# A change to a kernel

A Trainium2 kernel in raw Bass. Each change is traced through the code before it is run; then its result is given, and at the end why.

## The inputs

From the reference program:

~~~python
D_MODEL = 1024
BATCH = 1
SEQ = 128
DEPTH = 2
DEC_BATCH = 1
DEC_SEQ = 256
PAST_LEN = 128
GRID_W = 64
N_A_LAYERS = (DEPTH + 1) // 2
N_C_LAYERS = DEPTH // 2
MIX_W = D_MODEL
A_W = MIX_W // 2
HD_A = 64
H_A = A_W // HD_A
W_LORA = 64
A_LORA = 64
G_LORA = 128
A_COLS = 3 * A_W + 2 * W_LORA + 2 * A_LORA + G_LORA
B_W = MIX_W - A_W
H_B = 4
GD_B = B_W // H_B
CHUNK = 128
AB_COLS = A_COLS + 2 * B_W
CONV_W = 31
CONV_HALF = CONV_W // 2
N_KEYS = 128
N_EXPERTS = N_KEYS * N_KEYS
PEER_HEADS = 8
PEER_TOPK = 16
D_QUERY = 256
D_HALF = D_QUERY // 2
PEER_BLOCK = 128
EPS = 1e-6
LN_EPS = 1e-5
GN_EPS = 64e-5
kernel_name = 'hybrid_rwkv7_gmlp_conformer_peer_dit_step'
~~~

The reference program's inputs, by name, type and shape:

~~~text
x_prompt: float32 [1, 128, 1024]
x_sample: float32 [1, 256, 1024]
state_rwkv: float32 [1, 1, 2, 8, 64, 64]
c: float32 [1, 1024]
c_ctx: float32 [1024]
w_mod: float32 [2, 1024, 6144]
b_mod: float32 [2, 6144]
norm1: float32 [2, 1024]
norm2: float32 [2, 1024]
norm_f: float32 [1024]
w_in_ab: float32 [1, 1024, 2944]
mu_a: float32 [1, 1920]
w0: float32 [1, 2, 512]
w2: float32 [1, 2, 64, 512]
a0: float32 [1, 2, 512]
a2: float32 [1, 2, 64, 512]
g2: float32 [1, 128, 512]
k_k: float32 [1, 512]
k_a: float32 [1, 512]
r_k: float32 [1, 512]
lnx_g: float32 [1, 512]
lnx_b: float32 [1, 512]
lnv_g: float32 [1, 512]
lnv_b: float32 [1, 512]
w_s: float32 [1, 4, 128, 128]
b_s: float32 [1, 4, 128]
w_out_ab: float32 [1, 1024, 1024]
w_pw1: float32 [1, 1024, 2048]
b_pw1: float32 [1, 2048]
conv_k: float32 [1, 31, 1024]
conv_b: float32 [1, 1024]
lnc_g: float32 [1, 1024]
lnc_b: float32 [1, 1024]
w_pw2: float32 [1, 1024, 1024]
b_pw2: float32 [1, 1024]
w_query: float32 [2, 1024, 2048]
sub_keys: float32 [2, 2, 128, 128]
expert_u: float32 [2, 16384, 1024]
expert_v: float32 [2, 16384, 1024]
~~~

## The kernel

This version passes the check below. Parts that the changes do not touch are left out, as marked.

~~~python
from contextlib import ExitStack
import numpy as np
import concourse.bass as bass
from concourse import mybir
P = 128
D = 1024
DC = D // P
T_CTX, T_LAT = 128, 256
T = T_CTX + T_LAT
GROUPS = ((0, T_CTX), (T_CTX, T))
A_W = 512
HEAD = 64
NP_ = A_W // P
A_CH = 15
IN_CH = 23
CHUNK = 64
NCH = T // CHUNK
TS = T + 1
LAT0 = T_CTX + 1
CONV_W, HALO = 31, 15
ROW = 64
NROW = T // ROW
ROWP = ROW + 2 * HALO
DVE_TAPS = 19
POOL_TAPS = CONV_W - DVE_TAPS
TAP_STEP, TAP_ROUND = 4, 4
NK = 128
RING = 4
SPLIT = 4
IN_SPLIT = 3
QT = 4
JQ = NK // QT
GRP = T // JQ
SEQ_TILES = 16 + NK * 2
ALU = mybir.AluOpType
ACT = mybir.ActivationFunctionType
AX = mybir.AxisListType.X
F32 = mybir.dt.float32
F32R = mybir.dt.float32r
BF16 = mybir.dt.bfloat16
U32 = mybir.dt.uint32
EPS, LN_EPS, GN_EPS = 1e-6, 1e-5, 64e-5
DECAY = float(np.exp(-0.5))
LOWEST = -3.4e38
SMALL = [
# ... lines 46 to 49 left out
MIXER = [
# ... lines 51 to 56 left out
def offsets(entries):
    at, out = 0, {}
    for name, n in entries:
        out[name] = (at, n)
        at += n
    return out, at
SM, NSMALL = offsets(SMALL)
MX, NMIXER = offsets(MIXER)
STREAM = [("mod%d" % _k, DC) for _k in range(6)] + [("in", IN_CH), ("mod6", DC), ("mod7", DC), ("mod8", DC),
                                                ("mod9", DC), ("out", 8), ("peer0", SEQ_TILES), ("pw1", 16),
                                                ("mod10", DC), ("mod11", DC), ("pw2", 8), ("peer1", SEQ_TILES)]
POS, _at = {}, 0
for _part, _n in STREAM:
    POS[_part] = _at
    _at += _n
N_DENSE0 = POS["peer0"]
N_DENSE = POS["peer1"] - SEQ_TILES
T_Q0, T_PW1, T_Q1 = N_DENSE0, N_DENSE0 + 16, N_DENSE + 16
EARLY = 2
def dense(n):
    return n + 1 - (SEQ_TILES if n >= POS["pw1"] else 0)
START = [("q", j) for j in range(16)] + [("u", j) for j in range(JQ)]
N_START = len(START)
PHASES = (
# ... lines 81 to 86 left out
def val(i, a, b):
    return i * a + b
class Steps:
    def __init__(self, eng, sem):
        self.eng, self.sem, self.n = eng, sem, 0
    def mark(self, ins):
        self.n += 1
        ins.then_inc(self.sem, 1)
    def settle(self):
        self.eng.wait_ge(self.sem, self.n)
    def link(self, ins):
        self.mark(ins)
        self.settle()
def tcol(c):
    return c * CHUNK + (1 if c * CHUNK >= T_CTX else 0)
SEG = ((0, 0, T_CTX), (T_CTX, LAT0, T_LAT))
SCAN = (
# ... lines 104 to 106 left out
MOD_COL = 448
PARTS = ((0, 0), (0, 1), (1, 0))
LEVELS = (2, 4, 8, 16, 32)
def pair_jobs(d):
    jobs = [("LT", "V"), ("LAK", "V"), ("MRB", "V"), ("MRK", "V")]
    if d == 0:
        jobs.append(("VTOK", "A"))
    jobs.append(("D0", "V"))
    for n in LEVELS:
        jobs.append(("F%d" % n, "A"))
        jobs.append(("GT%d" % n, "V"))
        if n != LEVELS[-1]:
            jobs.append(("TR%d" % n, "A"))
    jobs += [("BTOK", "A"), ("KTOK", "A")]
    return [(name, g, e) for name, e in jobs for g in range(3)]
def scan_jobs(d):
    out = []
    for s in range(4):
        out += [("X", s, "A"), ("U", s, "A"), ("S", s, "V"), ("Y", s, "V")]
    return out
RW_JOBS = []
for _d in range(2):
    RW_JOBS += [(_d,) + j for j in pair_jobs(_d)] + [(_d,) + j for j in scan_jobs(_d)]
RW_AT = {j[:3]: i for i, j in enumerate(RW_JOBS)}
RW_EV = []
# ... lines 132 to 135 left out
def build_trunk(nc, x_t, small_d, mixer_d, w_tiles, e_u, e_v, y_t, s_new):
    ctx = ExitStack()
    with ctx:
        def sb(name, cols, dt=F32):
            return ctx.enter_context(nc.sbuf_tensor(name, [P, cols], dt))
        def sem(name):
            return ctx.enter_context(nc.semaphore(name))
        x_sb = sb("x_sb", DC * T)
        x3 = x_sb[:, :].rearrange("p (c t) -> p c t", t=T)
        ring = sb("ring", RING * D)
        small = sb("small", NSMALL)
        modv = sb("modv", 192)
        scale = sb("scale", 2 * 2 * 16)
        silc = sb("silc", 16)
        epsb = sb("epsb", 4)
        IN_AT = 20032
        MROW = 2 * D
        ARENA = 44096 - NMIXER - DC * T - 4
        with ExitStack() as mixers:
            h_sb = mixers.enter_context(nc.sbuf_tensor("h_sb", [P, DC * T + 4], F32))
            smallm = mixers.enter_context(nc.sbuf_tensor("smallm", [P, NMIXER], F32))
            arena = mixers.enter_context(nc.sbuf_tensor("arena", [P, ARENA], F32))
        with ExitStack() as parts:
            parts.enter_context(nc.sbuf_tensor("before_parts", [P, DC * T + 4 + NMIXER + IN_AT], F32))
            in_split = parts.enter_context(nc.sbuf_tensor("in_split", [P, IN_SPLIT * 2 * D], F32R))
            in_h = parts.enter_context(nc.sbuf_tensor("in_h", [P, 2 * DC * T], F32R))
        assert IN_AT + IN_SPLIT * 2 * D + 2 * DC * T <= ARENA - MROW
        in_hp = in_h[:, :].rearrange("p (x c t) -> p x c t", x=2, t=T)
        h3 = h_sb[:, 0:DC * T].rearrange("p (c t) -> p c t", t=T)
        split = sb("split", SPLIT * 2 * D, F32R)
        h_parts = sb("h_parts", 2 * DC * T, F32R)
        hp4 = h_parts[:, :].rearrange("p (x c t) -> p x c t", x=2, t=T)
        coef_parts = sb("coef_parts", 2 * 2 * T, F32R)
        cp4 = coef_parts[:, :].rearrange("p (s x t) -> p s x t", s=2, t=T)
        routes_t = sb("routes_t", 2 * T)
        gate_t = sb("gate_t", 3 * T, BF16)
        hot_i = sb("hot_i", 2 * GRP * P, BF16)
        hot_j = sb("hot_j", GRP * JQ, BF16)
        hot_g = sb("hot_g", GRP * 3 * JQ, BF16)
        gate_sum = sb("gate_sum", GRP // 2 * JQ)
        QW = JQ * T
        gated = sb("gated", 2 * QW)
        bank = [ctx.enter_context(nc.psum_tensor("bank%d" % i, [P, 512], F32)) for i in range(8)]
        def sm(name, a=0, b=None):
            buf, at = (small, SM) if name in SM else (smallm, MX)
            o, n = at[name]
            return buf[:, o + a:o + (n if b is None else b)]
        def ar(o, n):
            assert o + n <= ARENA, (o, n)
            return arena[:, o:o + n]
# ... lines 186 to 188 left out
        s_small = sem("small_landed")
# ... lines 190 to 192 left out
        hi_ready = sem("tile_rounded")
        lo_ready = sem("tile_rest_ready")
# ... lines 195 to 210 left out
        pool_init = sem("pool_init")
        a_step = sem("act_step")
        v_step = sem("dve_step")
# ... lines 214 to 266 left out
        oh_ready = sem("one_hots_ready")
# ... lines 268 to 278 left out
        ZP = o
        zp = ar(o, A_CH * (TS + 2)).rearrange("p (c t) -> p c t", t=TS + 2)
        GM = ZP + A_CH * (TS + 2)
# ... lines 282 to 290 left out
        def take(n):
            nonlocal o
            r = ar(o, n)
            o += n
            return r
        def c4(a):
            return a.rearrange("p (c t) -> p c t", t=TS)
# ... lines 298 to 316 left out
        CO = DC * NROW * ROWP
# ... lines 318 to 320 left out
        lroot = ar(CO + 9216 + T, T)
        lrstd = ar(CO + 9216 + 2 * T, T)
        glug = ar(CO + 9216 + 3 * T, 2 * T).rearrange("p (c t) -> p c t", t=T)
        pw2t = ar(CO + 9216 + 5 * T, 2 * T).rearrange("p (c t) -> p c t", t=T)
        prod = ar(CO + 9216 + 7 * T, 2 * POOL_TAPS * T).rearrange("p (s w t) -> p s w t", s=2, t=T)
        buf4 = gated[:, :].rearrange("p (w j t) -> p w j t", w=2, t=T)
        oh_i = hot_i[:, :].rearrange("p (s t i) -> p s t i", s=2, i=P)
        oh_j = hot_j[:, :].rearrange("p (t j) -> p t j", j=JQ)
        oh_g = hot_g[:, :].rearrange("p (t y j) -> p t y j", t=GRP, y=3)
        routeT = routes_t[:, :].rearrange("p (k t) -> p k t", t=T)
        gateT = gate_t[:, :].rearrange("p (y t) -> p y t", t=T)
        gate_rest = hot_i[:, 0:2 * T].bitcast(F32)
        psq = gated[:, 0:3072].rearrange("p (c t) -> p c t", t=T)
        ph = gated[:, 3072:6144].rearrange("p (c t) -> p c t", t=T)
        fsq = gated[:, QW:QW + 3072].rearrange("p (c t) -> p c t", t=T)
# ... lines 336 to 339 left out
        def take(n):
            nonlocal o
            r = gated[:, o:o + n]
            o += n
            assert o <= 2 * QW
            return r
# ... lines 346 to 366 left out
        def norm_bufs(which):
            return ((sq3, h3, root, rstd), (psq, ph, proot, prstd), (fsq, ph, proot, prstd))[which]
        def row(a, m):
            return a[:, m, :].rearrange("p (r t) -> p r t", t=ROW)
        block = ctx.enter_context(nc.Block())
        @block.sync
        def _(sp):
            def put(n, src, free, count):
                if free is not None:
                    sp.wait_ge(free, count)
                sl = n % RING
                sp.dma_start(ring[:, sl * D:(sl + 1) * D], src).then_inc(w_land[sl], 16)
            def load(n, src):
                m = n - RING
                if m < 0:
                    put(n, src, None, 0)
                elif m < N_DENSE0:
                    put(n, src, dense_used, dense(m))
                elif m < POS["pw1"]:
                    put(n, src, lo_ready, m - N_DENSE0 + 1)
                elif m < POS["peer1"]:
                    put(n, src, dense_used, dense(m))
                else:
                    put(n, src, lo_ready, SEQ_TILES + m - POS["peer1"] + 1)
            def experts(l, wq):
# ... lines 392 to 395 left out
                for first, uq, vq, _ in PHASES:
                    kinds = [(e_u, uq)] * (uq is not None) + [(e_v, vq)] * (vq is not None)
                    steps = 4 // len(kinds)
                    with sp.Fori(0, JQ // steps) as it:
                        for k in range(4):
                            src, q = kinds[k % len(kinds)]
                            j = val(it, steps, q * JQ + k // len(kinds))
                            put(base + first + k, src[l, bass.ds(j, 1), :, :].rearrange("o i d -> (o i) d"),
                                lo_ready, val(it, 4, E0 + first + k - RING + 1))
            sp.dma_start(small[:, :], small_d).then_inc(s_small, 16)
            xd = x_t.rearrange("(c p) t -> p c t", p=P)
            half = NMIXER // 2
# ... lines 408 to 429 left out
        def _(pool):
            pool.memset(zp[:, :, 0:1], 0.0).then_inc(pool_init, 1)
            pool.memset(zp[:, :, T_CTX + 1:T_CTX + 2], 0.0).then_inc(pool_init, 1)
            pool.memset(zp[:, :, TS + 1:TS + 2], 0.0).then_inc(pool_init, 1)
            pool.memset(epsb[:, 0:1], EPS).then_inc(pool_init, 1)
            pool.memset(epsb[:, 1:2], LN_EPS).then_inc(pool_init, 1)
            pool.memset(epsb[:, 2:3], GN_EPS).then_inc(pool_init, 1)
            def rests(l):
                n0, e0 = POS["peer%d" % l], SEQ_TILES * l
                def rest(k, i=0):
                    r, p_ = (n0 + k) % RING, (e0 + k) % SPLIT
                    pool.wait_ge(hi_ready, val(i, 4, e0 + k + 1))
                    pool.tensor_tensor(split[:, (2 * p_ + 1) * D:(2 * p_ + 2) * D], ring[:, r * D:(r + 1) * D],
                                       split[:, 2 * p_ * D:(2 * p_ + 1) * D].bitcast(F32), ALU.subtract)\
                        .then_inc(lo_ready, 1)
                rest(0)
                for c in range(DC):
                    pool.wait_ge(hi_h, DC * l + c + 1)
                    pool.tensor_tensor(hp4[:, 1, c], ph[:, c], hp4[:, 0, c].bitcast(F32), ALU.subtract)\
                        .then_inc(lo_h, 1)
                for k in range(1, 4):
                    rest(k)
                with pool.Fori(0, SEQ_TILES // 4 - 1) as it:
                    for k in range(4, 8):
                        rest(k, it)
            for m in range(IN_CH):
                if m == 1:
                    for c in range(DC):
                        pool.wait_ge(in_h_hi, c + 1)
                        pool.tensor_tensor(in_hp[:, 1, c], h3[:, c], in_hp[:, 0, c].bitcast(F32), ALU.subtract)\
                            .then_inc(in_h_lo, 1)
                r, o = (POS["in"] + m) % RING * D, m % IN_SPLIT * 2 * D
                pool.wait_ge(in_hi, m + 1)
                pool.tensor_tensor(in_split[:, o + D:o + 2 * D], ring[:, r:r + D], in_split[:, o:o + D].bitcast(F32),
                                   ALU.subtract).then_inc(in_lo, 1)
            rests(0)
            pool.wait_ge(h_ready, 24)
            pool.memset(zc[:, :, :, :], 0.0).then_inc(pool_init, 1)
            for m in range(DC):
                pool.wait_ge(prod_ready, POOL_TAPS * (m + 1))
                pr = prod[:, m % 2]
                q = POOL_TAPS // 4
                pool.tensor_tensor(pr[:, 0:2 * q], pr[:, 0:2 * q], pr[:, 2 * q:4 * q], ALU.add).then_inc(pool_tap, 1)
                pool.wait_ge(pool_tap, 4 * m + 1)
                pool.tensor_tensor(pr[:, 0:q], pr[:, 0:q], pr[:, q:2 * q], ALU.add).then_inc(pool_tap, 1)
                pool.wait_ge(pool_tap, 4 * m + 2)
                pool.tensor_tensor(pr[:, 0], pr[:, 0], pr[:, 1], ALU.add).then_inc(pool_tap, 1)
                pool.wait_ge(pool_tap, 4 * m + 3)
                pool.tensor_tensor(acq[:, m, :], pr[:, 0], pr[:, 2], ALU.add).then_inc(pool_tap, 1)
            rests(1)
        @block.scalar
        def _(act):
            st = Steps(act, a_step)
            norm_n = [0]
            def mod_evac(k):
                act.wait_ge(dense_used, dense(POS["mod%d" % k] + 7))
                if k >= 2:
                    act.wait_ge(row_mm, k - 1)
                for hf in range(2):
                    ins = act.activation(mrow[:, (k % 2) * D + hf * 512:(k % 2) * D + (hf + 1) * 512],
                                         bank[2 * (k % 2) + hf][0:2, :], ACT.Copy)
                ins.then_inc(row_ready, 1)
            def round_tile(l, e, it=None):
                n = POS["peer%d" % l] + e
                r, p_ = n % RING, (SEQ_TILES * l + e) % SPLIT
                i = 0 if it is None else it
                act.wait_ge(w_land[r], val(i, 16, 16 * (n // RING + 1)))
                act.wait_ge(tile_used, val(i, 4, SEQ_TILES * l + e + 1))
                act.activation(split[:, 2 * p_ * D:(2 * p_ + 1) * D], ring[:, r * D:(r + 1) * D], ACT.Copy)\
                   .then_inc(hi_ready, 1)
            def in_round(m):
                n = POS["in"] + m
                act.wait_ge(w_land[n % RING], 16 * (n // RING + 1))
                o = m % IN_SPLIT * 2 * D
                act.activation(in_split[:, o:o + D], ring[:, n % RING * D:(n % RING + 1) * D], ACT.Copy)\
                   .then_inc(in_hi, 1)
# ... lines 506 to 537 left out
            act.sem_inc(gelu_done, 2)
            act.wait_ge(s_small, 16)
            act.activation(silc[:, :], sm("cvec"), ACT.Silu).then_inc(silc_ready, 1)
            act.wait_ge(pool_init, 6)
# ... lines 542 to 545 left out
            for m in range(IN_CH):
                act.wait_ge(dense_used, dense(POS["in"] + m))
                if m + IN_SPLIT < IN_CH:
                    in_round(m + IN_SPLIT)
# ... lines 550 to 624 left out
            def peer_act(l):
# ... lines 626 to 628 left out
                for e, (kind, j) in enumerate(START):
                    act.wait_ge(tile_used, E0 + e + 1 + SPLIT)
                    if kind == "q":
                        if j >= 2:
# ... lines 633 to 646 left out
                for first, uq, vq, gq_ in PHASES:
# ... lines 648 to 650 left out
                    def coef_hi(i, s):
                        v = val(i, steps, V0 + vq * JQ + s)
                        sl = s % 2
                        act.activation(cp4[:, sl, 0, :],
                                       buf4[:, vq % 2, bass.ds(val(i, steps, s), 1), :].rearrange("p o t -> p (o t)"),
                                       ACT.Copy).then_inc(chi, 1)
                    def body(i, last):
                        for s in range(steps):
                            e = first + w * s
                            if uq is not None:
                                act.wait_ge(tile_used, val(i, 4, E0 + e + 1 + SPLIT))
                                if vq is not None:
                                    act.wait_ge(clo, val(i, steps, V0 + vq * JQ + s + 1))
                                round_tile(l, e + SPLIT, it=i)
                                ub = 6 if vq is not None else (6, 5)[s % 2]
                                act.activation(buf4[:, uq % 2, bass.ds(val(i, steps, s), 1), :]
                                               .rearrange("p o t -> p (o t)"), bank[ub][:, 0:T], ACT.Gelu)\
                                   .then_inc(gelu_done, 1)
                                e += 1
                            if vq is not None:
                                if not (last and s == steps - 1):
                                    coef_hi(i, s + 1)
                                if not (last and vq == QT - 1):
                                    act.wait_ge(tile_used, val(i, 4, E0 + e + 1 + SPLIT))
                                    round_tile(l, e + SPLIT, it=i)
                                else:
                                    act.wait_ge(tile_used, val(i, 4, E0 + e + 1 + SPLIT))
# ... lines 678 to 688 left out
            def scores(l, j):
                act.wait_ge(s_mm, 16 * l + j + 1)
                if 16 * l + j >= 2:
                    act.wait_ge(s_free, 16 * l + j - 1)
                act.activation(sc_sb[:, j % 2, :, :], bank[2 + j % 2][:, 0:T].rearrange("p (b k) -> p b k", k=P),
                               ACT.Copy).then_inc(s_evac, 1)
# ... lines 695 to 736 left out
        def _(pe):
            norm_n = [0]
            def landed(n):
                pe.wait_ge(w_land[n % RING], 16 * (n // RING + 1))
            def wt(n, c):
                o = (n % RING) * D + c * P
                return ring[:, o:o + P]
            def norm_pe(which=0):
                sq3 = norm_bufs(which)[0]
                u = norm_n[0]
                norm_n[0] += 1
                for c in range(DC):
                    pe.wait_ge(sq_ready, DC * u + c + 1)
                    mm = pe.matmul(bank[0][:, 0:T], sm("mean_d"), sq3[:, c, :], start=(c == 0), stop=(c == DC - 1))
                mm.then_inc(ss_ready, 1)
            def linear(n, out, rhs, ready=None, before=0):
                landed(n)
                for c in range(DC):
                    if ready is not None:
                        pe.wait_ge(ready, before + c + 1)
                    mm = pe.matmul(out, wt(n, c), rhs[c], start=(c == 0), stop=(c == DC - 1))
                mm.then_inc(dense_used, 1)
# ... lines 759 to 763 left out
            def mod_rows(k):
                if k >= 2:
                    pe.wait_ge(row_ready, k - 1)
                for c in range(DC):
                    n = POS["mod%d" % k] + c
                    landed(n)
                    for hf in range(2):
                        o = (n % RING) * D + hf * 512
                        mm = pe.matmul(bank[2 * (k % 2) + hf][0:2, :], sil[:, c, :], ring[:, o:o + 512],
                                       start=(c == 0), stop=(c == DC - 1))
                    mm.then_inc(dense_used, 1)
            def mod_turn(k):
                pe.wait_ge(row_ready, k + 1)
                if k >= 1:
                    pe.wait_ge(mod_added, k)
                for c in range(8):
                    o = MOD_COL + 2 * c
                    mm = pe.matmul(bank[7][:, o:o + 2], mrow[:, (k % 2) * D + c * P:(k % 2) * D + (c + 1) * P],
                                   sm("ident", 0, 2)[0:2], start=True, stop=True)
                mm.then_inc(row_mm, 1)
# ... lines 784 to 829 left out
            for p in range(4):
                pe.matmul(bank[p][:, 0:TS], sm("head_sum"), tmp2[:, p, :], start=True, stop=True).then_inc(kk_ss, 1)
            mod_turn(6)
            mod_turn(7)
            pe.wait_ge(mod_added, 8)
            def H(hp):
                return slice(hp * 64, hp * 64 + 64)
            for d in range(2):
# ... lines 838 to 843 left out
                for p in range(4):
                    pe.matmul(bank[p][:, 0:TS], sm("w2", p * P, (p + 1) * P)[q], th[q], start=True, stop=True)\
                      .then_inc(lw_mm, 1)
                    pe.matmul(bank[4 + p][:, 0:TS], sm("a2", p * P, (p + 1) * P)[q], zs[q, 13, :], start=True,
                              stop=True).then_inc(lw_mm, 1)
                pe.wait_ge(lw_ev, 8 * d + 8)
                mod_rows(8 + d)
# ... lines 851 to 861 left out
                    def unit(a, w, hp):
                        return a[H(hp), g * 512 + w * 64:g * 512 + w * 64 + 64]
                    def tok(a, w, hp):
                        c0 = tcol(2 * g + w // 4)
                        return a[H(hp), w % 4, c0:c0 + 64]
# ... lines 867 to 880 left out
                                    def un(a):
                                        return a[hh, g3 * 512 + w * 64:g3 * 512 + w * 64 + 64]
# ... lines 883 to 949 left out
            for p in range(4):
                pe.matmul(bank[p][:, 0:TS], sm("head_mean"), ysum[:, p, :], start=True, stop=True).then_inc(st_mm, 1)
            pe.wait_ge(act_ready, 8)
            for p in range(4):
# ... lines 954 to 956 left out
            for p in range(4):
                pe.matmul(bank[p][:, 0:TS], sm("head_sum"), tmp0[:, p, :], start=True, stop=True).then_inc(kk_ss, 1)
            pe.wait_ge(st_rt, 8)
            for p in range(4):
# ... lines 961 to 980 left out
            def peer_pe(l):
                E0, U0, V0, M0 = SEQ_TILES * l, NK * l, NK * l, NK * l
                def part(e, x, a, b):
                    o = (2 * ((E0 + e) % SPLIT) + x) * D
                    return split[:, o + a:o + b]
                def product(e, out, chunks):
                    for c in chunks:
                        for x, y in PARTS:
                            mm = pe.matmul(out, part(e, x, c * P, (c + 1) * P), hp4[:, y, c, :],
                                           start=(c == 0 and x == 0 and y == 0), stop=(c == DC - 1 and x == 1))
                    return mm
                def score(j):
                    c = j % 2
                    pe.wait_ge(q_evac, 16 * l + j + 1)
                    if 16 * l + j >= 2:
                        pe.wait_ge(s_evac, 16 * l + j - 1)
                    for b in range(3):
                        mm = pe.matmul(bank[2 + j % 2][:, b * P:(b + 1) * P], q_sb[:, j % 2, b * P:(b + 1) * P],
                                       sm("sk", (2 * l + c) * P, (2 * l + c + 1) * P), start=True, stop=True)
                    mm.then_inc(s_mm, 1)
                for e, (kind, j) in enumerate(START):
                    pe.wait_ge(lo_ready, E0 + e + 1)
                    if e == 0:
                        for c in range(DC - 1):
# ... lines 1005 to 1013 left out
                    else:
                        pe.wait_ge(gelu_done, U0 + j + 1)
                        product(e, bank[6 + j % 2][:, 0:T], range(DC)).then_inc(tile_used, 1)
                    if 1 <= e <= 16:
# ... lines 1018 to 1023 left out
                for first, uq, vq, gq_ in PHASES:
# ... lines 1025 to 1027 left out
                    if vq == 0:
                        pe.wait_ge(gelu_done, U0 + 2 * JQ + 2)
                        pe.wait_ge(mult_done, M0 + JQ + 2)
                        for b in range(6):
                            pe.matmul(bank[b][:, :], sm("zeros"), x_sb[:, 0:512], start=True, stop=True)
                    def tokens(i, s):
                        gb = 7 if (vq is not None) else (7, 4)[s % 2]
                        pe.wait_ge(mult_done, val(i, steps, M0 + gq_ * JQ + s + (2 if vq is not None else 1)))
                        pe.wait_ge(oh_ready, val(i, 2 * steps, 2 * (M0 + gq_ * JQ + s + 1)))
                        for x in range(GRP):
                            for y in range(3):
                                mm = pe.matmul(bank[gb][:, x * JQ:(x + 1) * JQ], oh_i[:, s % 2, x, :],
                                               oh_g[:, x, y, :], start=(y == 0), stop=(y == 2))
                        mm.then_inc(tok_mm, 1)
                    def half_tokens(i, s, h):
                        g = M0 + gq_ * JQ + s
                        if h == 0:
                            pe.wait_ge(mult_done, val(i, steps, g + 2))
                            pe.wait_ge(oh_ready, val(i, 2 * steps, 2 * (g + 1)))
                        else:
                            pe.wait_ge(half_done, val(i, steps, H0 + s + 1))
                        for x in range(GRP // 2):
                            o, t = x * 2 * JQ, h * GRP // 2 + x
                            pe.matmul(bank[7][:, o:o + 2 * JQ], oh_i[:, s % 2, t, :],
                                      oh_g[:, t, 0:2, :].rearrange("p y j -> p (y j)"), start=True, stop=False)
                            mm = pe.matmul(bank[7][:, o:o + JQ], oh_i[:, s % 2, t, :], oh_g[:, t, 2, :],
                                           start=False, stop=True)
                        mm.then_inc(tok_mm if h else half_mm, 1)
                    def values(e, sl):
                        for b in range(3):
                            for hf in range(2):
                                for x, y in PARTS:
                                    mm = pe.matmul(bank[2 * b + hf][:, :], cp4[:, sl, x, b * P:(b + 1) * P],
                                                   part(e, y, hf * 512, (hf + 1) * 512), start=False, stop=True,
                                                   skip_group_check=True)
                        mm.then_inc(tile_used, 1)
                    def body(i):
                        for s in range(steps):
                            e = first + w * s
                            ub = 6 if vq is not None else (6, 5)[s % 2]
                            if uq is not None:
                                pe.wait_ge(lo_ready, val(i, 4, E0 + e + 1))
                                pe.wait_ge(gelu_done, val(i, steps, U0 + uq * JQ + s + (2 if vq is not None else 1)))
                                product(e, bank[ub][:, 0:T], range(DC)).then_inc(tile_used, 1)
                                if w == 2:
                                    half_tokens(i, s, 0)
                                e += 1
                            if vq is not None:
                                pe.wait_ge(lo_ready, val(i, 4, E0 + e + 1))
                                pe.wait_ge(clo, val(i, steps, V0 + vq * JQ + s + 1))
                                values(e, s % 2)
                            if w == 2:
                                half_tokens(i, s, 1)
                            elif gq_ is not None:
                                tokens(i, s)
# ... lines 1083 to 1096 left out
            def mean(c):
                pe.wait_ge(conv_done, c + 1)
                return pe.matmul(bank[4][:, 0:T], sm("mean_d"), acc[:, c, :], start=(c == 0), stop=(c == DC - 1))
# ... lines 1100 to 1128 left out
            norm_pe(2)
        @block.vector
        def _(dve):
            st = Steps(dve, v_step)
            norm_n = [0]
            dve.sem_inc(mult_done, 2)
            def bc(ap, shape):
                return ap.to_broadcast(shape)
            def norm_dve(l, which):
                sq3, h3, root, rstd = norm_bufs(which)
                final = which == 2
                u = norm_n[0]
                norm_n[0] += 1
                dve.wait_ge(rt_ready, u + 1)
                st.link(dve.reciprocal(rstd, root))
                if final:
                    for c in range(DC):
                        dve.scalar_tensor_tensor(h3[:, c, :], x3[:, c, :], sm("norm_f", c, c + 1), rstd,
                                                 ALU.mult, ALU.mult).then_inc(y_ready, 1)
                    return
                dve.wait_ge(mod_ready, 2 * l + which + 1)
                a, b = GROUPS[0]
                first = st.n
                for c in range(DC + 1):
                    if c < DC:
                        st.mark(dve.tensor_tensor(sq3[:, c, :], x3[:, c, :], rstd, ALU.mult))
                    if c >= 1:
                        dve.wait_ge(v_step, first + c)
                        dve.tensor_scalar(h3[:, c - 1, a:b], sq3[:, c - 1, a:b], scale5[:, l, which, c - 1, 0:1],
                                          mod4[:, l, 24 * which + c - 1, 0:1], ALU.mult, ALU.add)\
                           .then_inc(xn_ready, 1)
# ... lines 1160 to 1186 left out
            for g in range(4):
                dve.wait_ge(st_mm, g + 1)
                dve.tensor_tensor(gc[:, g, :], gv[:, g, :], bank[g][:, 0:T], ALU.subtract).then_inc(st_in, 1)
            for g in range(4):
                dve.wait_ge(st_rt, g + 1)
# ... lines 1192 to 1209 left out
            for d in range(2):
# ... lines 1211 to 1216 left out
                dve.wait_ge(lw_sum, 2 * d + 2)
                dve.tensor_tensor(tmp1, tmp3, tmp1, ALU.subtract).then_inc(lw_sum, 1)
                st.mark(dve.scalar_tensor_tensor(bt_, nkk, -1.0, tmp2, ALU.mult, ALU.mult))
                st.settle()
# ... lines 1221 to 1246 left out
                def band(lev):
                    o = (d * 6 + lev) * 64
                    return sm("bands", o, o + 64).unsqueeze(1).to_broadcast([P, 8, 64])
# ... lines 1250 to 1255 left out
                    def grp(a):
                        return a[:, g * 512:(g + 1) * 512].rearrange("p (w t) -> p w t", t=64)
# ... lines 1258 to 1337 left out
            def residual(l, gate, c, src, done):
                for g, (a, b) in enumerate(GROUPS):
                    ins = dve.scalar_tensor_tensor(x3[:, c, a:b], src[:, a:b], mod4[:, l, gate + c, g:g + 1],
                                                   x3[:, c, a:b], ALU.mult, ALU.add)
                    if done is not None:
                        ins.then_inc(done, 1)
                return ins
            for m in range(8):
                dve.wait_ge(dense_used, dense(POS["out"] + m))
                residual(0, 16, m, bank[m], None).then_inc(res_done, 1)
            dve.wait_ge(res_done, 8)
# ... lines 1349 to 1368 left out
            def peer_dve(l):
# ... lines 1370 to 1411 left out
                dve.tensor_tensor(routes[:, 2].rearrange("p b (h k) -> p b h k", k=16), ge,
                                  gsum.to_broadcast([P, 3, 8, 16]), ALU.mult).then_inc(route, 1)
                dve.wait_ge(route_e, 3 * l + 3)
                st.link(dve.tensor_tensor(gate_rest, bank[4][:, 0:T], gateT[:, 0, :], ALU.subtract))
                st.link(dve.tensor_copy(gateT[:, 1, :], gate_rest))
                st.link(dve.tensor_tensor(gate_rest, gate_rest, gateT[:, 1, :], ALU.subtract))
                st.link(dve.tensor_copy(gateT[:, 2, :], gate_rest))
                V0, M0, U0 = NK * l, NK * l, NK * l
                for first, uq, vq, gq_ in PHASES:
                    w = 2 if uq is not None and vq is not None else 1
                    steps = 4 // w
                    H0 = 2 * JQ * l + JQ * (vq or 0)
                    n = JQ // steps
                    def hots(i, s):
                        g = M0 + gq_ * JQ + s
                        t = bass.ds(val(i, steps * GRP, s * GRP), GRP)
                        dve.wait_ge(tok_mm, val(i, steps, g + 1))
                        dve.tensor_tensor(oh_i[:, s % 2], sm("iota").unsqueeze(1).to_broadcast([P, GRP, P]),
                                          routeT[:, 0, t].unsqueeze(2).to_broadcast([P, GRP, P]), ALU.is_equal)\
                           .then_inc(oh_ready, 1)
                        dve.wait_ge(oh_ready, val(i, 2 * steps, 2 * g + 1))
                        dve.tensor_tensor(oh_j, sm("iota", gq_ * JQ, (gq_ + 1) * JQ).unsqueeze(1)
                                          .to_broadcast([P, GRP, JQ]),
                                          routeT[:, 1, t].unsqueeze(2).to_broadcast([P, GRP, JQ]), ALU.is_equal)\
                           .then_inc(col_ready, 1)
                    def gated_cols(i, s):
                        t = bass.ds(val(i, steps * GRP, s * GRP), GRP)
                        dve.wait_ge(col_ready, val(i, steps, M0 + gq_ * JQ + s + 1))
                        dve.tensor_tensor(oh_g, oh_j.unsqueeze(2).to_broadcast([P, GRP, 3, JQ]),
                                          gateT[:, :, t].rearrange("p y t -> p t y").unsqueeze(3)
                                          .to_broadcast([P, GRP, 3, JQ]), ALU.mult).then_inc(oh_ready, 1)
                    def coef_lo(i, s):
                        sl = s % 2
                        dve.wait_ge(chi, val(i, steps, V0 + vq * JQ + s + 1))
                        dve.tensor_tensor(cp4[:, sl, 1, :],
                                          buf4[:, vq % 2, bass.ds(val(i, steps, s), 1), :]
                                          .rearrange("p o t -> p (o t)"),
                                          cp4[:, sl, 0, :].bitcast(F32), ALU.subtract).then_inc(clo, 1)
                    def gate_half(i, s, h):
                        n = val(i, steps, H0 + s + 1)
                        if h == 0:
                            dve.wait_ge(half_mm, n)
                        else:
                            dve.wait_ge(tok_mm, val(i, steps, M0 + gq_ * JQ + s + 3))
                        cols = bank[7][:, 0:GRP * JQ].rearrange("p (t y j) -> p j t y", y=2, j=JQ)
                        total = gate_sum[:, :].rearrange("p (j t) -> p j t", j=JQ)
                        dst = buf4[:, gq_ % 2, :, bass.ds(val(i, steps * GRP, s * GRP + h * GRP // 2), GRP // 2)]
                        dve.tensor_reduce(total, cols, AX, ALU.add).then_inc(sum_ready, 1)
                        dve.wait_ge(sum_ready, val(i, 2 * steps, 2 * H0 + 2 * s + h + 1))
                        dve.tensor_tensor(dst, total, dst, ALU.mult).then_inc(mult_done if h else half_done, 1)
                    def body(i, last):
                        for s in range(steps):
                            end = last and s == steps - 1
                            if gq_ is not None and not end:
                                hots(i, s + 1)
                            if vq is not None and not end:
                                coef_lo(i, s + 1)
                            if w == 2:
                                gate_half(i, s, 0)
                                gate_half(i, s, 1)
                                if not end:
                                    gated_cols(i, s + 1)
                                continue
                            if gq_ is not None:
                                gb = 7 if (vq is not None) else (7, 4)[s % 2]
                                dve.wait_ge(tok_mm, val(i, steps, M0 + gq_ * JQ + s + 3))
                                dst = buf4[:, gq_ % 2, :, bass.ds(val(i, steps * GRP, s * GRP), GRP)]
                                dve.tensor_tensor(dst, bank[gb][:, 0:JQ * GRP].rearrange("p (t j) -> p j t", j=JQ),
                                                  dst, ALU.mult).then_inc(mult_done, 1)
                                if not end:
                                    gated_cols(i, s + 1)
                    if vq is not None:
                        coef_lo(0, 0)
                    if gq_ is not None:
                        dve.wait_ge(gelu_done, U0 + (gq_ + 1) * JQ + 2)
                        hots(0, 0)
                        gated_cols(0, 0)
                    with dve.Fori(0, n - 1) as it:
# ... lines 1490 to 1498 left out
            def conv(m, i, t):
                out = row((acc, accs)[t % 2], m)
                dve.wait_ge(conv_tap, val(i, TAP_ROUND, m * DVE_TAPS + t - 1))
                dve.scalar_tensor_tensor(out, zc[:, m, :, bass.ds(val(i, TAP_ROUND, t), ROW)],
                                         small[:, bass.ds(val(i, DC * TAP_ROUND, SM["conv_k"][0] + DC * t + m), 1)],
                                         out, ALU.mult, ALU.add).then_inc(conv_tap, 1)
            def conv_join(m):
                dve.wait_ge(pool_tap, 4 * (m + 1))
                dve.wait_ge(conv_tap, DVE_TAPS * (m + 1))
                st.link(dve.tensor_tensor(acc[:, m, :], acc[:, m, :], accs[:, m, :], ALU.add))
                dve.tensor_tensor(acc[:, m, :], acc[:, m, :], acq[:, m, :], ALU.add).then_inc(conv_done, 1)
# ... lines 1510 to 1529 left out
            for c in range(DC):
                dve.tensor_tensor(accs[:, c, :], acc[:, c, :], bank[4][:, 0:T], ALU.subtract).then_inc(st_in, 1)
            dve.wait_ge(st_in, 13)
            dve.wait_ge(st_rt, 9)
# ... lines 1534 to 1546 left out
def _constants():
# ... lines 1548 to 1554 left out
    c["iota"] = np.tile(np.arange(P), (P, 1))
# ... lines 1556 to 1571 left out
    c["keep"] = np.tile(keep.reshape(1, -1), (P, 1))
# ... lines 1573 to 1575 left out
def _cols(v):
    return v.reshape(-1, P).T
def _tiles(w):
    n = w.shape[1] // P
    return w.reshape(DC, P, n, P).transpose(2, 1, 0, 3).reshape(n, P, D)
def kernel(**inputs):
# ... lines 1582 to 1584 left out
    sm = _constants()
# ... lines 1586 to 1594 left out
        sm[k] = _cols(a[k][0])
# ... lines 1596 to 1614 left out
            _tiles(a["w_query"][0]), pw1, mod[1][32:48], _tiles(a["w_pw2"][0]),
            _tiles(a["w_query"][1])], 0)
    e_u = np.ascontiguousarray(a["expert_u"].reshape(2, NK, NK, DC, P).transpose(0, 2, 4, 3, 1)).reshape(2, NK, P, D)
    x_t = np.ascontiguousarray(cc([a["x_prompt"][0], a["x_sample"][0]], 0).T)
    arrays = {"x_t": x_t, "small": small, "mixer": mixer, "w_tiles": w, "e_u": e_u,
              "e_v": a["expert_v"].reshape(2, NK, NK, D)}
    nc = _bacc.Bacc("TRN2", target_bir_lowering=False, num_devices=1)
    ap = {k: nc.dram_tensor("in_" + k, v.shape, F32, kind="ExternalInput").ap() for k, v in arrays.items()}
    y_t = nc.dram_tensor("y_t", (D, T), F32, kind="ExternalOutput").ap()
    s_new = nc.dram_tensor("s_new", (2, NP_, P, HEAD), F32, kind="ExternalOutput").ap()
    build_trunk(nc, ap["x_t"], ap["small"], ap["mixer"], ap["w_tiles"], ap["e_u"],
                ap["e_v"].rearrange("l i j d -> l j i d"), y_t, s_new)
    r = _run(nc, [{"in_" + k: v for k, v in arrays.items()}], core_ids=[0]).results[0]
# ... lines 1628 to 1631 left out
~~~

## The check

Each version is built for the chip and then run in the instruction-level simulator with its race detector on. The run must end, and the outputs must be finite and agree with the reference within bounds. A version can fail by a data race, a semaphore race, a deadlock, NaN or inf, wrong values, a read of memory that it has not written, or a refusal by the build. The simulator fills memory that was never written with NaN and refuses most reads of bytes that still belong to an earlier tile.

## Change 1, to the kernel above

~~~diff
--- before.py
+++ after.py
@@ -32,6 +32,7 @@
 JQ = NK // QT
 GRP = T // JQ
 SEQ_TILES = 16 + NK * 2
+POOL_TILES = 16 + JQ + SPLIT
 ALU = mybir.AluOpType
 ACT = mybir.ActivationFunctionType
 AX = mybir.AxisListType.X
@@ -148,6 +149,7 @@
         scale = sb("scale", 2 * 2 * 16)
         silc = sb("silc", 16)
         epsb = sb("epsb", 4)
+        iota_rep = sb("iota_rep", P * GRP, BF16)
         IN_AT = 20032
         MROW = 2 * D
         ARENA = 44096 - NMIXER - DC * T - 4
@@ -167,7 +169,7 @@
         hp4 = h_parts[:, :].rearrange("p (x c t) -> p x c t", x=2, t=T)
         coef_parts = sb("coef_parts", 2 * 2 * T, F32R)
         cp4 = coef_parts[:, :].rearrange("p (s x t) -> p s x t", s=2, t=T)
-        routes_t = sb("routes_t", 2 * T)
+        routes_t = sb("routes_t", 2 * T, BF16)
         gate_t = sb("gate_t", 3 * T, BF16)
         hot_i = sb("hot_i", 2 * GRP * P, BF16)
         hot_j = sb("hot_j", GRP * JQ, BF16)
@@ -324,9 +326,10 @@
         pw2t = ar(CO + 9216 + 5 * T, 2 * T).rearrange("p (c t) -> p c t", t=T)
         prod = ar(CO + 9216 + 7 * T, 2 * POOL_TAPS * T).rearrange("p (s w t) -> p s w t", s=2, t=T)
         buf4 = gated[:, :].rearrange("p (w j t) -> p w j t", w=2, t=T)
-        oh_i = hot_i[:, :].rearrange("p (s t i) -> p s t i", s=2, i=P)
-        oh_j = hot_j[:, :].rearrange("p (t j) -> p t j", j=JQ)
-        oh_g = hot_g[:, :].rearrange("p (t y j) -> p t y j", t=GRP, y=3)
+        oh_i = hot_i[:, :].rearrange("p (s i t) -> p s i t", s=2, t=GRP)
+        oh_j = hot_j[:, :].rearrange("p (j t) -> p j t", t=GRP)
+        oh_g = hot_g[:, :].rearrange("p (y j t) -> p y j t", t=GRP, y=3)
+        iota3 = iota_rep[:, :].rearrange("p (i t) -> p i t", t=GRP)
         routeT = routes_t[:, :].rearrange("p (k t) -> p k t", t=T)
         gateT = gate_t[:, :].rearrange("p (y t) -> p y t", t=T)
         gate_rest = hot_i[:, 0:2 * T].bitcast(F32)
@@ -449,7 +452,7 @@
                         .then_inc(lo_h, 1)
                 for k in range(1, 4):
                     rest(k)
-                with pool.Fori(0, SEQ_TILES // 4 - 1) as it:
+                with pool.Fori(0, POOL_TILES // 4 - 1) as it:
                     for k in range(4, 8):
                         rest(k, it)
             for m in range(IN_CH):
@@ -1036,8 +1039,8 @@
                         pe.wait_ge(oh_ready, val(i, 2 * steps, 2 * (M0 + gq_ * JQ + s + 1)))
                         for x in range(GRP):
                             for y in range(3):
-                                mm = pe.matmul(bank[gb][:, x * JQ:(x + 1) * JQ], oh_i[:, s % 2, x, :],
-                                               oh_g[:, x, y, :], start=(y == 0), stop=(y == 2))
+                                mm = pe.matmul(bank[gb][:, x * JQ:(x + 1) * JQ], oh_i[:, s % 2, :, x],
+                                               oh_g[:, y, :, x], start=(y == 0), stop=(y == 2))
                         mm.then_inc(tok_mm, 1)
                     def half_tokens(i, s, h):
                         g = M0 + gq_ * JQ + s
@@ -1048,9 +1051,9 @@
                             pe.wait_ge(half_done, val(i, steps, H0 + s + 1))
                         for x in range(GRP // 2):
                             o, t = x * 2 * JQ, h * GRP // 2 + x
-                            pe.matmul(bank[7][:, o:o + 2 * JQ], oh_i[:, s % 2, t, :],
-                                      oh_g[:, t, 0:2, :].rearrange("p y j -> p (y j)"), start=True, stop=False)
-                            mm = pe.matmul(bank[7][:, o:o + JQ], oh_i[:, s % 2, t, :], oh_g[:, t, 2, :],
+                            pe.matmul(bank[7][:, o:o + 2 * JQ], oh_i[:, s % 2, :, t],
+                                      oh_g[:, 0:2, :, t].rearrange("p y j -> p (y j)"), start=True, stop=False)
+                            mm = pe.matmul(bank[7][:, o:o + JQ], oh_i[:, s % 2, :, t], oh_g[:, 2, :, t],
                                            start=False, stop=True)
                         mm.then_inc(tok_mm if h else half_mm, 1)
                     def values(e, sl):
@@ -1132,6 +1135,8 @@
             st = Steps(dve, v_step)
             norm_n = [0]
             dve.sem_inc(mult_done, 2)
+            dve.wait_ge(s_small, 16)
+            st.mark(dve.tensor_copy(iota3, sm("iota").unsqueeze(2).to_broadcast([P, P, GRP])))
             def bc(ap, shape):
                 return ap.to_broadcast(shape)
             def norm_dve(l, which):
@@ -1416,7 +1421,8 @@
                 st.link(dve.tensor_copy(gateT[:, 1, :], gate_rest))
                 st.link(dve.tensor_tensor(gate_rest, gate_rest, gateT[:, 1, :], ALU.subtract))
                 st.link(dve.tensor_copy(gateT[:, 2, :], gate_rest))
-                V0, M0, U0 = NK * l, NK * l, NK * l
+                E0, V0, M0, U0 = SEQ_TILES * l, NK * l, NK * l, NK * l
+                dve.wait_ge(lo_ready, E0 + POOL_TILES)
                 for first, uq, vq, gq_ in PHASES:
                     w = 2 if uq is not None and vq is not None else 1
                     steps = 4 // w
@@ -1426,20 +1432,25 @@
                         g = M0 + gq_ * JQ + s
                         t = bass.ds(val(i, steps * GRP, s * GRP), GRP)
                         dve.wait_ge(tok_mm, val(i, steps, g + 1))
-                        dve.tensor_tensor(oh_i[:, s % 2], sm("iota").unsqueeze(1).to_broadcast([P, GRP, P]),
-                                          routeT[:, 0, t].unsqueeze(2).to_broadcast([P, GRP, P]), ALU.is_equal)\
+                        dve.tensor_tensor(oh_i[:, s % 2], iota3,
+                                          routeT[:, 0, t].unsqueeze(1).to_broadcast([P, P, GRP]), ALU.is_equal)\
                            .then_inc(oh_ready, 1)
                         dve.wait_ge(oh_ready, val(i, 2 * steps, 2 * g + 1))
-                        dve.tensor_tensor(oh_j, sm("iota", gq_ * JQ, (gq_ + 1) * JQ).unsqueeze(1)
-                                          .to_broadcast([P, GRP, JQ]),
-                                          routeT[:, 1, t].unsqueeze(2).to_broadcast([P, GRP, JQ]), ALU.is_equal)\
+                        dve.tensor_tensor(oh_j, iota3[:, gq_ * JQ:(gq_ + 1) * JQ],
+                                          routeT[:, 1, t].unsqueeze(1).to_broadcast([P, JQ, GRP]), ALU.is_equal)\
                            .then_inc(col_ready, 1)
                     def gated_cols(i, s):
                         t = bass.ds(val(i, steps * GRP, s * GRP), GRP)
                         dve.wait_ge(col_ready, val(i, steps, M0 + gq_ * JQ + s + 1))
-                        dve.tensor_tensor(oh_g, oh_j.unsqueeze(2).to_broadcast([P, GRP, 3, JQ]),
-                                          gateT[:, :, t].rearrange("p y t -> p t y").unsqueeze(3)
-                                          .to_broadcast([P, GRP, 3, JQ]), ALU.mult).then_inc(oh_ready, 1)
+                        dve.tensor_tensor(oh_g, oh_j.unsqueeze(1).to_broadcast([P, 3, JQ, GRP]),
+                                          gateT[:, :, t].unsqueeze(2).to_broadcast([P, 3, JQ, GRP]), ALU.mult)\
+                           .then_inc(oh_ready, 1)
+                    def rest(i, e):
+                        r, p_ = (POS["peer%d" % l] + e) % RING, (E0 + e) % SPLIT
+                        dve.wait_ge(hi_ready, val(i, 4, E0 + e + 1))
+                        dve.tensor_tensor(split[:, (2 * p_ + 1) * D:(2 * p_ + 2) * D], ring[:, r * D:(r + 1) * D],
+                                          split[:, 2 * p_ * D:(2 * p_ + 1) * D].bitcast(F32), ALU.subtract)\
+                           .then_inc(lo_ready, 1)
                     def coef_lo(i, s):
                         sl = s % 2
                         dve.wait_ge(chi, val(i, steps, V0 + vq * JQ + s + 1))
@@ -1462,15 +1473,18 @@
                     def body(i, last):
                         for s in range(steps):
                             end = last and s == steps - 1
+                            e = first + w * s + SPLIT
                             if gq_ is not None and not end:
                                 hots(i, s + 1)
                             if vq is not None and not end:
                                 coef_lo(i, s + 1)
                             if w == 2:
                                 gate_half(i, s, 0)
+                                rest(i, e)
                                 gate_half(i, s, 1)
                                 if not end:
                                     gated_cols(i, s + 1)
+                                rest(i, e + 1)
                                 continue
                             if gq_ is not None:
                                 gb = 7 if (vq is not None) else (7, 4)[s % 2]
@@ -1480,6 +1494,8 @@
                                                   dst, ALU.mult).then_inc(mult_done, 1)
                                 if not end:
                                     gated_cols(i, s + 1)
+                            if not (last and vq == QT - 1):
+                                rest(i, e)
                     if vq is not None:
                         coef_lo(0, 0)
                     if gq_ is not None:
@@ -1618,7 +1634,7 @@
     x_t = np.ascontiguousarray(cc([a["x_prompt"][0], a["x_sample"][0]], 0).T)
     arrays = {"x_t": x_t, "small": small, "mixer": mixer, "w_tiles": w, "e_u": e_u,
               "e_v": a["expert_v"].reshape(2, NK, NK, D)}
-    nc = _bacc.Bacc("TRN2", target_bir_lowering=False, num_devices=1)
+    nc = _bacc.Bacc("TRN2", target_bir_lowering=False, num_devices=1, dynamic_dma_scratch_size=1024)
     ap = {k: nc.dram_tensor("in_" + k, v.shape, F32, kind="ExternalInput").ap() for k, v in arrays.items()}
     y_t = nc.dram_tensor("y_t", (D, T), F32, kind="ExternalOutput").ap()
     s_new = nc.dram_tensor("s_new", (2, NP_, P, HEAD), F32, kind="ExternalOutput").ap()
~~~

### Trace

1. Hunks in order.
- `POOL_TILES = 16 + JQ + SPLIT` = 16+32+4 = 52.
- `iota_rep`: new permanent BF16 tensor, 128*12 elements (GRP = 384/32 = 12).
- `routes_t` goes F32 to BF16.
- `oh_i`, `oh_j`, `oh_g` views now put t innermost; `iota3` views `iota_rep`.
- Pool's `rests` loop is shortened to `POOL_TILES // 4 - 1` trips.
- `tokens` and `half_tokens` slice the new views (banks 7 and 4).
- DVE fills `iota3` at its start, marking `v_step`.
- `peer_dve` gains `E0` and a wait on `lo_ready`.
- `hots` and `gated_cols` use the new layout.
- DVE `rest` writes `split` from `ring`, waits `hi_ready`, increments `lo_ready`; it has three call sites in `body`.
- `dynamic_dma_scratch_size=1024`.

2. Space, per partition in bytes. Permanent: x_sb 12288, ring 16384, modv 768, scale 256, silc 64, epsb 16 = 29776, plus 4*NSMALL. The overlaid region is the larger of two sets. The mixers hold 44096 floats = 176384. The peer set was 32768+24576+6144+3072+2304+6144+768+2304+768+98304 = 177152 and is now 175616. The peak goes from 206928 to 29776+3072+176384 = 209232, plus 4*NSMALL. Growth is 2304. The Trainium skill's SBUF page gives about 208 KiB usable after a 16 KiB descriptor scratch for software-generated descriptors; the constructor argument asks for a smaller one. The printed DMAs are issued by `sp`, and that page's companion on DMA says hardware generation has no SBUF ring. NSMALL is left out, so the total cannot be formed, but the growth is much smaller than the 15 KiB released if the argument is in bytes.

3. Do the overlays move? `split`, `h_parts`, `coef_parts` and `routes_t` keep their starts relative to the mixers. From `gate_t` on, everything starts 1536 bytes lower, so `gated` starts at float 19328 instead of 19712. `psq` and `ph` therefore cover other arena words. Ordering in `norm_act` is left out; the printed chain shows residuals signalled by `res_done` for the first norm. `iota_rep` is allocated before the `mixers` stack and so is not overlaid. No printed access makes the shift harmful.

4. Who writes `iota3` before its first read? `dve.wait_ge(s_small, 16)` precedes the `tensor_copy`, and `small` lands by one DMA with that increment. The broadcast of `sm("iota")` gives [P,128,12], element (i,t) = i; 0..127 is exact in BF16. VectorE does not make a same-engine read safe by program order. The mark raises `st.n`, and the first `st.link` in `norm_dve` waits `v_step` at the new total, which covers the copy long before `hots`. Later `first + c` values are taken from `st.n`, so they shift too.

5. Does BF16 `routes_t` lose anything? Its writer is left out. The values compared are key indices against 0..127, so a cast of an index is exact. `gateT` already had three BF16 parts.

6. Are the layouts consistent? `oh_i[:, s % 2]` is [P,128,12]; `routeT[:, 0, t].unsqueeze(1)` broadcasts 12 tokens over i. The PE reads `oh_i[:, s % 2, :, x]`: 128 columns, step 12. `oh_j` is [P,32,12], and `iota3[:, gq_*JQ:...]` takes the same key range as before. `oh_g` is [P,3,32,12]; `gateT[:, :, t].unsqueeze(2)` gives [P,3,1,12]. `oh_g[:, 0:2, :, t]` has strides 384 and 12 with 32 keys, and 32*12 = 384, so `p (y j)` merges to 64 elements of step 12. The bank columns are unchanged: first y,j at o, then y=2 added over the first 32. Starts are 2-byte aligned. Three free dimensions match the old count. Strides cost speed only.

7. Tile counts. Pool does tiles 0..3, then 12 trips of four: 4..51, total 52. START is 16+32 = 48 tiles. PHASES is left out, but 272-48 = 224 = 32+64+64+32+32, consistent with firsts 48, 80, 144, 208, 240. DVE's `e = first + w*s + SPLIT` starts at 52. Phase 1 gives 52..83, phase 2 gives 84..147, phase 3 gives 148..211, phase 4 gives 212..243. The last phase gives 244..271, since its final four steps are skipped by `last and vq == QT - 1`. This agrees with ACT's own condition on `round_tile`. Slots are taken modulo 4, and each trip advances four tiles, so static slots stay right.

8. Can two engines on `lo_ready` confuse a wait? DVE waits `lo_ready` >= E0+52 before its first increment, so Pool's 52 all precede. For l=1, Pool reaches `rests(1)` only after `h_ready` 24 and the conv sums on `prod_ready`, which lie behind layer 0's result; PE's last layer-0 tile needed `lo_ready` 272. Pool's 273rd increment thus follows DVE's 272nd.

9. Does the new entry wait hang? Tile 51's rounding is ACT's START step 47, waiting `tile_used` E0+52, which with the four-tile lead means PE used tile 47. PE's START products of kind `u` need `gelu_done` from ACT. DVE's routing work comes before this wait, and its old `gelu_done` wait of quarter 0 required all START gelus anyway. No cycle is visible.

10. Phase 1, s=0: DVE waits `tok_mm` for group 0, multiplies, then `rest(52)` waits `hi_ready` 53. ACT's round of 52 needs `tile_used` 53, met by PE's product of 48, which precedes its tokens. The ring load of 52 needs `lo_ready` 49, met. PE first needs tile 52 at s=4. The last step gives tile 83 after tile 79's use.

11. Phase 2, step s: DVE runs `hots`, then `coef_lo(s+1)`, whose `chi` ACT issues after rounding 84+2s and the gelu. That gelu needs product 80+2s and `clo` for s, given one step earlier. Then `gate_half` 0 waits `half_mm`, right after the product. `rest(84+2s)` needs the rounding just named. `gate_half` 1 needs PE's values of 81+2s, whose low part DVE made at step s-2. `rest(85+2s)` follows ACT's rounding after that use. At s=0 PE needs tiles 80 and 81, made in phase 1; at s=31 DVE makes 146 and 147. No engine waits on a later DVE item.

12. Phases 4 and 5: `coef_lo(s+1)` needs only ACT's `coef_hi`, issued before ACT waits for the values tile. `rest(212+s)` needs tile 208+s used, whose low part is at least two steps old. In phase 5, s=0, `rest(244)` needs tile 240 used; `clo` for it was given by `coef_lo(0,0)`. This closes too.

13. Is the `split` low slot free at the DVE write? `hi_ready` e+1 comes from ACT after `tile_used` e+1, meaning tile e-4 was consumed by PE. Ring refill waits `lo_ready` e+1, after DVE's read. Operands are SBUF, two inputs at partition 0, legal for VectorE; `coef_lo` has the same F32R form.

14. Forecast. No fault follows from the printed lines. The riskiest new access is DVE's write of `split`, closed by `dve.wait_ge(hi_ready, val(i, 4, E0 + e + 1))` together with ACT's `tile_used` wait. Residual doubt rests on the scratch argument and the shifted overlay. The version is expected to pass.

Verdict before the run: it passes the check (chance of passing: 82 in 100).

### Result

The version passed the check. It also gave the right result on a Trainium2 chip.

## Why change 1 passed

A near version failed with a data race:

~~~text
RaceCondition: Single-core race (core 0)
WRITE(iota_rep) without proper synchronization with prior op WRITE(arena) which is Pool instruction #5, but this WRITE is only synchronized with Pool instructions through #4.
Prior Instruction I-1095 :  PL Memset out=[dt.float32@arena_set+5775:[[35519, 128], [387, 15]]] mode=Const constant=0  update:S[pool_init]++1
Current Instruction I-14069 : DVE TensorCopy wait:S[small_landed]>=16 out=[dt.bfloat16@iota_rep_set:[[1536, 128], [1, 1536]]] in=[dt.float32@small_set+256:[[1472, 128], [1, 128], [0, 12]]]  update:S[dve_step]++1
~~~

From that version to this one:

~~~diff
--- before.py
+++ after.py
@@ -150,4 +150,5 @@
         silc = sb("silc", 16)
         epsb = sb("epsb", 4)
+        iota_rep = sb("iota_rep", P * GRP, BF16)
         IN_AT = 20032
         MROW = 2 * D
@@ -170,5 +171,4 @@
         cp4 = coef_parts[:, :].rearrange("p (s x t) -> p s x t", s=2, t=T)
         routes_t = sb("routes_t", 2 * T, BF16)
-        iota_rep = sb("iota_rep", P * GRP, BF16)
         gate_t = sb("gate_t", 3 * T, BF16)
         hot_i = sb("hot_i", 2 * GRP * P, BF16)
~~~

Replicating `iota` once at the head of the DVE program is safest or most fragile by where `iota_rep` lives. The copy waits only on `dve.wait_ge(s_small, 16)`; nothing printed before it waits on `pool_init`. So nothing orders it after Pool's opening memsets, which clear columns of `zp`, and `zp` lies in `arena`. What keeps it right is placement: `iota_rep = sb("iota_rep", P * GRP, BF16)` stands before `with ExitStack() as mixers`, so its bytes are shared with none of the overlaid tensors.

The near version allocated it after `routes_t`, once the mixers' space had been given back. Recounted, it began (32768+24576+6144+1536)/4 = 16256 floats past the start of `h_sb`. The message gives `arena` 35519 floats per row, so NMIXER is 5501, `arena` starts at about 8580, and `iota_rep` covered arena floats from about 7670 to about 8440. The memset at 5775 in steps of 387 hits 7710 and 8097. The message names that pair: I-1095 and I-14069, the DVE copy being synchronized with Pool only through #4.

A wait on that memset alone would still leave `zp`'s later contents in the same bytes (not run). The deciding rule, that overlapping writes by two engines need an ordering, comes from the message; the overlap comes from the code.

The trace in hindsight. Step 3 decided it: "`iota_rep` is allocated before the `mixers` stack and so is not overlaid"; step 4 covers its source and the later read.

Step 2 could not form the total. The near message shows `small` rows of 1472 floats, so the peak is 209232+5888 = 215120 bytes, 2128 above 208 KiB and below 224 KiB. The scratch argument is therefore load-bearing by the Trainium skill's SBUF figure, and the pass settles that the build accepts it.

Steps 3, 5, 7 and 9 rested on left-out lines: the shifted `gated` users, the `routes_t` writer, PHASES, and the starting counts. The pass shows no fault there in the run checked, and the chip result was right.

To carry over. When a new constant buffer is filled at the start of a program, check whether its allocation lies inside space reused from an earlier, closed stack, and which engine is writing those bytes at that time.
